# A change to a kernel

A Trainium2 kernel in Tile. Each change is traced through the code before it is run; then its result is given, and at the end why.

## The inputs

From the reference program:

~~~python
D_MODEL = 1024
BATCH = 1
SEQ = 256
DEPTH = 1
D_RNN = 1024
RNN_BLOCKS = 16
RNN_BW = D_RNN // RNN_BLOCKS
CONV_W = 4
LRU_C = 8.0
N_HEADS = 16
N_KV = 4
HEAD_DIM = 64
GROUP = N_HEADS // N_KV
WINDOW = 128
BLOCK_Q = 128
Q_DIM = N_HEADS * HEAD_DIM
KV_DIM = N_KV * HEAD_DIM
N_EXPERTS = 32
TOP_K = 4
D_FF = 1024
SWIGLU_LIMIT = 7.0
SWIGLU_ALPHA = 1.702
MOE_BLOCK = 128
EPS = 1e-6
SPLITS = (D_RNN, D_RNN, Q_DIM, KV_DIM, KV_DIM, D_MODEL, D_MODEL)
D_IN = sum(SPLITS)
kernel_name = "hybrid_rglru_swa_sink_moe_block"
_drawn_inputs = setup_inputs
def setup_inputs(seed: int = 0) -> dict:
    key = jax.random.key(seed)
    ks = jax.random.split(key, 24)
    f32 = jnp.float32
    L = DEPTH
    def nrm(k, shape, scale):
        return jax.random.normal(k, shape, f32) * scale
    def gain(k, shape):
        return 1.0 + 0.05 * jax.random.normal(k, shape, f32)
    u = jax.random.uniform(ks[12], (L, D_RNN), f32, 0.9, 0.999)
    sig = u ** (1.0 / LRU_C)
    rg_lambda = jnp.log(sig) - jnp.log1p(-sig)
    return {
        "x": nrm(ks[0], (BATCH, SEQ, D_MODEL), 1.0),
        "c": nrm(ks[1], (BATCH, D_MODEL), 1.0),
        "w_ada": nrm(ks[2], (L, D_MODEL, 6 * D_MODEL), 0.5 * D_MODEL ** -0.5),
        "b_ada": nrm(ks[3], (L, 6 * D_MODEL), 0.02),
        "norm_pre_mix": gain(ks[4], (L, D_MODEL)),
        "norm_post_mix": gain(ks[5], (L, D_MODEL)),
        "norm_pre_ffn": gain(ks[6], (L, D_MODEL)),
        "norm_post_ffn": gain(ks[7], (L, D_MODEL)),
        "w_in": nrm(ks[8], (L, D_MODEL, D_IN), D_MODEL ** -0.5),
        "b_in": nrm(ks[9], (L, D_IN), 0.02),
        "conv_w": nrm(ks[10], (L, CONV_W, D_RNN), CONV_W ** -0.5),
        "conv_b": nrm(ks[11], (L, D_RNN), 0.02),
        "rg_w_a": nrm(ks[13], (L, RNN_BLOCKS, RNN_BW, RNN_BW), RNN_BW ** -0.5),
        "rg_b_a": nrm(ks[14], (L, D_RNN), 0.02),
        "rg_w_x": nrm(ks[15], (L, RNN_BLOCKS, RNN_BW, RNN_BW), RNN_BW ** -0.5),
        "rg_b_x": nrm(ks[16], (L, D_RNN), 0.02),
        "rg_lambda": rg_lambda,
        "attn_sinks": nrm(ks[17], (L, N_HEADS), 0.5),
        "w_o_rnn": nrm(ks[18], (L, D_RNN, D_MODEL), D_RNN ** -0.5),
        "w_o_attn": nrm(ks[19], (L, Q_DIM, D_MODEL), Q_DIM ** -0.5),
        "w_out": nrm(ks[20], (L, D_MODEL, D_MODEL), D_MODEL ** -0.5),
        "router_w": nrm(ks[21], (L, D_MODEL, N_EXPERTS), D_MODEL ** -0.5),
        "router_b": nrm(ks[22], (L, N_EXPERTS), 0.01),
        "moe_w1": nrm(jax.random.fold_in(ks[23], 0), (L, N_EXPERTS, D_MODEL, 2 * D_FF), D_MODEL ** -0.5),
        "moe_b1": nrm(jax.random.fold_in(ks[23], 1), (L, N_EXPERTS, 2 * D_FF), 0.02),
        "moe_w2": nrm(jax.random.fold_in(ks[23], 2), (L, N_EXPERTS, D_FF, D_MODEL), D_FF ** -0.5),
        "moe_b2": nrm(jax.random.fold_in(ks[23], 3), (L, N_EXPERTS, D_MODEL), 0.02),
    }
def setup_inputs(seed=0):
    import zlib
    import numpy as np
    out = dict(_drawn_inputs(seed))
    spreads = {}
    factors = {'norm_post_ffn': 4.123,
     'rg_b_a': 8.0,
     'rg_b_x': 8.0,
     'attn_sinks': 4.331,
     'router_b': 3.359,
     'moe_b1': 8.0,
     'moe_b2': 8.0}
    for name, (base, spread) in spreads.items():
        noise = np.random.default_rng([zlib.crc32(name.encode()), seed]).standard_normal(out[name].shape)
        drawn = base * np.exp(spread * noise) if base else spread * noise
        out[name] = __import__('jax').numpy.asarray(drawn.astype(out[name].dtype))
    for name, factor in factors.items():
        out[name] = (out[name] * factor).astype(out[name].dtype)
    return out
~~~

## The kernel

This version passes the check below. Parts that the changes do not touch are left out, as marked.

~~~python
import math
from contextlib import ExitStack
import concourse.bass as bass
import concourse.tile as tile
from concourse import mybir
from concourse._compat import with_exitstack
F32 = mybir.dt.float32
F32R = mybir.dt.float32r
I32 = mybir.dt.int32
AF = mybir.ActivationFunctionType
OP = mybir.AluOpType
AX = mybir.AxisListType
ENG = mybir.EngineType
P = 128
D = 1024
S = 256
KC = D // P
NH = 16
E = 32
CAP = 64
ROUNDS = ((0, CAP), (64, 32), (96, 64), (160, 64), (224, 32))
EPS = 1e-6
LIMIT = 7.0
ALPHA = 1.702
RING = 16
AGAIN = 6
NEG = -1.0e30
ADA_WITH = {2: 2, 3: 2, 4: 1, 5: 1, 8: 1, 9: 1, 10: 1, 12: 1, 13: 1, 14: 1, 15: 1, 18: 1, 19: 1, 20: 1}
BIG = 3.0e38
VEC = {}
# ... lines 31 to 36 left out
NVEC = _o
ROWS = {"v": (0, 256), "sink": (256, 16), "rb": (272, 32)}
NROW = 304
@with_exitstack
def tile_hybrid_block(ctx: ExitStack, tc: tile.TileContext, x_in, c, vecs, rows, w_ada, w_g1, w_qk, w_v, w_gate,
                      w_bd, w_or, w_oa, w_o, w_router, w1, b1, w2, b2, out):
    nc = tc.nc
    consts = ctx.enter_context(tc.tile_pool(name="consts", bufs=1))
    big = ctx.enter_context(tc.tile_pool(name="big", bufs=1))
    ring = ctx.enter_context(tc.tile_pool(name="ring", bufs=RING))
    sm = ctx.enter_context(tc.tile_pool(name="sm", bufs=2))
    psum = ctx.enter_context(tc.tile_pool(name="psum", bufs=1, space=bass.MemoryType.PSUM))
    before_experts = ExitStack()
    tmp = before_experts.enter_context(tc.tile_pool(name="tmp", bufs=8))
    ctx.enter_context(tc.manual_schedule())
    def wtile(src, shape, queue=nc.sync):
        t = ring.tile([P] + list(shape), F32, name="w", tag="w")
        queue.dma_start(out=t, in_=src)
        return t
    def rtile(shape, name):
        return ring.tile([P] + list(shape), F32, name=name, tag="w")
    def t2(shape=(512,), parts=P, name="t2"):
        return tmp.tile([parts] + list(shape), F32, name=name, tag="t2")
    def bank(tag, shape=(512,), parts=P):
        return psum.tile([parts] + list(shape), F32, name="bank_" + tag, tag=tag, bufs={"p": 3, "a": 5}[tag])
    x = big.tile([P, 2, D], F32, name="x", tag="x")
# ... lines 63 to 67 left out
    wada = [ring.tile([P, 2, D], F32, name="w", tag="w")]
    for n in range(2):
        nc.sync.dma_start(out=wada[0][:, n], in_=w_ada[0, :, n])
    vec = consts.tile([P, NVEC], F32, name="vec")
    nc.scalar.dma_start(out=vec, in_=vecs)
    def v(name, j=None):
        o, w = VEC[name]
        return vec[:, o:o + w] if j is None else vec[:, o + j:o + j + 1]
    small = consts.tile([P, 8], F32, name="small")
# ... lines 77 to 84 left out
    lt = consts.tile([P, 4, 8], F32, name="lt")
# ... lines 86 to 90 left out
    ident = consts.tile([P, P], F32, name="ident")
    nc.vector.tensor_scalar(ident, diff, 0.0, None, op0=OP.is_equal)
    ada = consts.tile([P, 48], F32, name="ada")
    def ada_dot(wt, n, j):
        nc.vector.scalar_tensor_tensor(wt[:, n], wt[:, n], 1.0, sc_, op0=OP.mult, op1=OP.mult,
                                       accum_out=ada[:, j:j + 1])
    def rstd(ss, n):
        r = sm.tile([P, 2], F32, name="rs")
        nc.scalar.activation(r[:, :n], ss, AF.Sqrt, bias=eps, scale=1.0 / D)
        nc.vector.reciprocal(r[:, :n], r[:, :n])
        return r
# ... lines 102 to 112 left out
    scb = consts.tile([P, KC], F32, name="scb")
# ... lines 114 to 117 left out
    am = consts.tile([P, 2, KC], F32, name="am")
    xr = big.tile([P, KC, S + 3], F32, name="xr", tag="A")
    nc.vector.memset(xr[:, :, 0:3], 0.0)
    def split(w, pool=True):
        parts = []
        for h in range(2):
            t = ring.tile([P, 2, D], F32R, name="hl", tag="w")
            c_ = slice(h * D, (h + 1) * D)
            nc.scalar.activation(t[:, 0], w[:, c_], AF.Copy)
            (nc.gpsimd if h and pool else nc.vector).tensor_tensor(t[:, 1], w[:, c_], t[:, 0], op=OP.subtract)
            parts.append((t[:, 0], t[:, 1]))
        return parts
    def mm3(o, w, z, start, stop, **kw):
        nc.tensor.matmul(o, w[1], z[0], start=start, stop=False, **kw)
        nc.tensor.matmul(o, w[0], z[1], start=False, stop=False, **kw)
        nc.tensor.matmul(o, w[0], z[0], start=False, stop=stop, **kw)
    hTh = big.tile([P, KC, S], F32R, name="hTh", tag="h")
    hTl = ring.tile([P, KC, S], F32R, name="hTl", tag="w")
    def split_h(k):
        nc.scalar.activation(hTh[:, k], hT[k], AF.Copy)
        nc.vector.tensor_tensor(hTl[:, k], hT[k], hTh[:, k], op=OP.subtract)
    def lru_scales():
        z, q, p = lt[:, 0], lt[:, 1], lt[:, 2]
        nc.vector.tensor_scalar(q, z, 2.0, None, op0=OP.add)
        nc.vector.reciprocal(q, q)
        nc.vector.tensor_tensor(z, z, q, op=OP.mult)
        nc.vector.tensor_tensor(q, z, z, op=OP.mult)
        nc.vector.tensor_scalar(p, q, 1.0 / 17, None, op0=OP.mult)
        for n in (15, 13, 11, 9, 7, 5, 3):
            nc.vector.scalar_tensor_tensor(p, p, 1.0 / n, q, op0=OP.add, op1=OP.mult)
        nc.vector.scalar_tensor_tensor(p, p, 1.0, z, op0=OP.add, op1=OP.mult)
        nc.vector.tensor_scalar(q, v("lam"), -0.5, 0.0, op0=OP.mult, op1=OP.max)
        nc.vector.tensor_tensor(p, p, q, op=OP.add)
        nc.vector.tensor_scalar(lt[:, 3], p, -16.0, None, op0=OP.mult)
        nc.vector.tensor_scalar(z, p, 16.0, None, op0=OP.mult)
    g1b = [bank("p") for _ in range(3)] + [bank("a") for _ in range(5)]
    PLAIN = 1
    for k in range(KC):
        if k:
            wada.append(wtile(w_ada[k], (2, D)))
            ada_dot(wada[k], 0, k)
            ada_dot(wada[k], 1, 8 + k)
# ... lines 160 to 162 left out
        nc.vector.scalar_tensor_tensor(am[:, 0, k:k + 1], ada[:, 8 + k:9 + k], scb[:, k:k + 1], v("n_pre_mix", k),
                                       op0=OP.add, op1=OP.mult)
        nc.vector.tensor_tensor(am[:, 1, k:k + 1], ada[:, k:k + 1], vec[:, o_ + k:o_ + k + 1], op=OP.add)
        if k == 1:
            lru_scales()
        hT[k] = t2((S,), name="hT")
        nc.vector.tensor_scalar(hT[k], xnT[:, k], am[:, 0, k:k + 1], am[:, 1, k:k + 1], op0=OP.mult, op1=OP.add)
        if k >= PLAIN:
            whl = split(wt)
            split_h(k)
        for f in range(16):
            o = g1b[f // 2][:, (f % 2) * S:(f % 2 + 1) * S]
            fs = slice(f * P, (f + 1) * P)
            if k < PLAIN:
                nc.tensor.matmul(o, wt[:, fs], hT[k], start=k == 0 and f % 2 == 0, stop=False,
                                 skip_group_check=True)
            else:
                mm3(o, [t[:, f % 8 * P:(f % 8 + 1) * P] for t in whl[f // 8]], (hTh[:, k], hTl[:, k]), False, k == KC - 1, skip_group_check=True)
        if 4 <= k < 4 + PLAIN:
            split_h(k - 4)
    iota = consts.tile([P, S], F32, name="iota")
    nc.gpsimd.iota(iota, pattern=[[1, S]], base=0, channel_multiplier=0, allow_small_or_imprecise_dtypes=True)
    nd = t2((P + S,), name="nd")
    nd0, nd1 = nd[:, :P], nd[:, P:]
    nc.gpsimd.iota(nd0, pattern=[[1, P]], base=0, channel_multiplier=-1, allow_small_or_imprecise_dtypes=True)
    nc.gpsimd.affine_select(out=nd0, in_=nd0, pattern=[[-1, P]], compare_op=OP.is_ge, fill=NEG, base=0,
                            channel_multiplier=1)
    nc.gpsimd.iota(nd1, pattern=[[1, S]], base=-P, channel_multiplier=-1, allow_small_or_imprecise_dtypes=True)
    nc.gpsimd.affine_select(out=nd1, in_=nd1, pattern=[[-1, S]], compare_op=OP.is_ge, fill=NEG, base=P,
                            channel_multiplier=1)
    nc.gpsimd.affine_select(out=nd1, in_=nd1, pattern=[[1, S]], compare_op=OP.is_ge, fill=NEG, base=-1,
                            channel_multiplier=-1)
    gr = big.tile([P, KC, S], F32, name="gr", tag="gr")
    qT = big.tile([P, KC, S], F32, name="qT", tag="q")
    kT = big.tile([P, 2, S], F32, name="kT", tag="k")
    vv = big.tile([P, 2, S], F32, name="vv", tag="v")
    nc.vector.tensor_scalar(v("b_q"), v("b_q"), 0.125, None, op0=OP.mult)
    def mm_pair(w, z, mid, late=False):
        b = bank("p", (2, S))
        turns = [(n, k) for n in range(2) for k in range(KC)]
        if late:
            turns.sort(key=lambda nk: nk[1])
        for i, (n, k) in enumerate(turns):
            if i == KC:
                mid()
            mm3(b[:, n], [t[:, k * P:(k + 1) * P] for t in w[n]], [t[:, k] for t in z], k == 0 and (n == 0 or not late),
                k == KC - 1, skip_group_check=True)
        return b
    def mm_v(w, z, mid):
        mid()
        b = bank("p", (2, S))
        for t in range(2):
            for k in range(KC):
                mm3(b[:, t], [u[:, k, t * P:(t + 1) * P] for u in z],
                    [u[:, k % 4 * S:(k % 4 + 1) * S] for u in w[k // 4]], k == 0, k == KC - 1)
        return b
    def ev_k(b):
        for n in range(2):
            nc.scalar.activation(kT[:, n], b[:, n], AF.Identity, bias=v("b_k", n))
    def ev_q(i, b):
        for n in range(2):
            f = 2 * i + n
            nc.scalar.activation(qT[:, f], b[:, n], AF.Identity, bias=v("b_q", f), scale=0.125)
    def ev_v(b):
        nc.vector.tensor_tensor(vv, b, row[:, None, 0:256].to_broadcast([P, 2, S]), op=OP.add)
    mgate = {}
    def ev_gate(i, b):
        if i % 4 == 0:
            mgate[i // 4] = big.tile([P, KC, S], F32, name="mgate", tag="A" if i >= 4 else "sgr")
        for n in range(2):
            f = 2 * (i % 4) + n
            nc.scalar.activation(mgate[i // 4][:, f], b[:, n], AF.Sigmoid if i >= 4 else AF.Identity,
                                 bias=v("b_ga_r" if i >= 4 else "b_ga_a", f))
    late = {}
    def ada_run(j):
        for n in range(2):
            ada_dot(late[j], n, 2 * j + n)
    xcs, U = {}, {}
    def unit(u):
        if u not in U:
            t = rtile((4, 2, S), "rnn")
            U[u] = [t[:, i] for i in range(4)]
        return U[u]
    def conv_start(u):
        xc = xcs[u] = t2((2, S), name="xc")
        for n in range(2):
            f = 2 * u + n
            nc.scalar.activation(xc[:, n], xr[:, f, 0:S], AF.Identity, scale=v("cw0", f), bias=v("cb", f))
    def conv(u):
        xc = xcs[u]
        for n in range(2):
            f = 2 * u + n
            for w in range(1, 4):
                nc.vector.scalar_tensor_tensor(xc[:, n], xr[:, f, w:w + S], v(f"cw{w}", f), xc[:, n],
                                               op0=OP.mult, op1=OP.add)
    def rnn_mm(u):
        xc = xcs[u]
        ba, bx = bank("a", (2, S)), bank("a", (2, S))
        for n in range(2):
            f = 2 * u + n
            for i, b in enumerate((ba, bx)):
                for h in range(2):
                    hs = slice(h * 64, (h + 1) * 64)
                    nc.tensor.matmul(b[hs, n], wbd[hs, i, f], xc[hs, n], start=True, stop=True)
        return ba, bx
    def rnn_gates(u, bb):
        _, r_, i_, a_ = unit(u)
        for n in range(2):
            f = 2 * u + n
            nc.scalar.activation(r_[:, n], bb[0][:, n], AF.Sigmoid, bias=v("rba", f))
            nc.scalar.activation(i_[:, n], bb[1][:, n], AF.Sigmoid, bias=v("rbx", f))
        nc.gpsimd.tensor_tensor(i_, xcs[u], i_, op=OP.mult)
    def gelu(u):
        g = gr[:, 2 * u:2 * u + 2]
        z = unit(u)[0]
        nc.vector.tensor_tensor(z, g, g, op=OP.mult)
        nc.vector.tensor_scalar(z, z, 0.044715, 1.0, op0=OP.mult, op1=OP.add)
        nc.gpsimd.tensor_tensor(z, z, g, op=OP.mult)
    def gelu2(u):
        g, z = gr[:, 2 * u:2 * u + 2], unit(u)[0]
        nc.scalar.activation(z, z, AF.Sigmoid, scale=2.0 * math.sqrt(2.0 / math.pi))
        nc.gpsimd.tensor_tensor(g, z, g, op=OP.mult)
    def decay(u):
        y, r_, i_, a_ = U[u]
        for n in range(2):
            f = 2 * u + n
            nc.scalar.activation(a_[:, n], r_[:, n], AF.Exp, scale=lt[:, 3, f:f + 1])
            nc.scalar.activation(r_[:, n], r_[:, n], AF.Tanh, scale=lt[:, 0, f:f + 1])
    def decay2(u):
        y, r_, i_, a_ = U[u]
        z = t2((2, S))
        nc.vector.tensor_tensor(z, a_, a_, op=OP.mult)
        nc.vector.scalar_tensor_tensor(r_, z, 1.0, r_, op0=OP.add, op1=OP.mult)
    def mult_sqrt(u):
        nc.scalar.activation(U[u][1], U[u][1], AF.Sqrt)
    yr, ya = [], []
    def scan(u):
        y, r_, i_, a_ = U[u]
        nc.vector.memset(r_[:, :, 0:1], 1.0)
        nc.vector.tensor_tensor(i_, i_, r_, op=OP.mult)
        for n in range(2):
            nc.vector.tensor_tensor_scan(y[:, n], a_[:, n], i_[:, n], 0.0, op0=OP.mult, op1=OP.add)
        c_ = slice(2 * u, 2 * u + 2)
        nc.vector.tensor_tensor(y, gr[:, c_], y, op=OP.mult)
    def y_parts(u):
        y, c_ = U[u][0], slice(2 * u, 2 * u + 2)
        if not yr:
            yr.extend(ring.tile([P, KC, S], F32R, name="yr", tag="w") for _ in range(2))
        nc.scalar.activation(yr[0][:, c_], y, AF.Copy)
        nc.vector.tensor_tensor(yr[1][:, c_], y, yr[0][:, c_], op=OP.subtract)
    slopes = [2.0 ** (-8.0 * (h + 1) / NH) for h in range(NH)]
    STEPS = ((0, (0, 1, 2, 3)), (1, (0, 1)), (1, (2, 3)))
    hold, mxs, nms, ess, dens = {}, {}, {}, {}, {}
    def att_mm(pr, st):
        blk, gs = STEPS[st]
        n = P * (blk + 1)
        bb = [bank("a", (len(gs), n)) for _ in range(2)]
        for i, g in enumerate(gs):
            for half in range(2):
                hs = slice(half * 64, (half + 1) * 64)
                nc.tensor.matmul(bb[half][:, i], qT[hs, pr * 4 + g, blk * P:(blk + 1) * P], kT[hs, pr, 0:n],
                                 start=True, stop=True)
        return bb
    def att_tile(pr, half, blk, g0):
        return hold[pr, half][:, blk + g0 // 2].rearrange("p (g n) -> p g n", n=P * (blk + 1))
    def att_max(pr, st, bb):
        if st == 0:
            for half in range(2):
                hold[pr, half] = rtile((3, 512), "att")
            mxs[pr] = sm.tile([P, 2, 8], F32, name="mx")
        blk, gs = STEPS[st]
        n = P * (blk + 1)
        nd = nd0 if blk == 0 else nd1
        for half in range(2):
            t = att_tile(pr, half, blk, gs[0])
            for i, g in enumerate(gs):
                nc.vector.scalar_tensor_tensor(t[:, i], nd[:, :n], slopes[pr * 8 + half * 4 + g], bb[half][:, i],
                                               op0=OP.mult, op1=OP.add)
            nc.vector.tensor_reduce(mxs[pr][:, blk, half * 4 + gs[0]:half * 4 + gs[0] + len(gs)], t, axis=AX.X,
                                    op=OP.max)
        if st == 2:
            skp = row[:, None, 256 + 8 * pr:264 + 8 * pr].to_broadcast([P, 2, 8])
            nms[pr], ess[pr], dens[pr] = [sm.tile([P, 2, 8], F32, name=n_) for n_ in ("nm", "es", "den")]
            nc.vector.tensor_tensor(mxs[pr], mxs[pr], skp, op=OP.max)
            nc.vector.tensor_scalar(nms[pr], mxs[pr], -1.0, None, op0=OP.mult)
            nc.vector.tensor_tensor(ess[pr], nms[pr], skp, op=OP.add)
    def att_exp(pr, half):
        if half == 0:
            nc.scalar.activation(ess[pr], ess[pr], AF.Exp)
        for blk, gs in STEPS:
            t = att_tile(pr, half, blk, gs[0])
            for i, g in enumerate(gs):
                h = half * 4 + g
                nc.scalar.activation(t[:, i], t[:, i], AF.Exp, bias=nms[pr][:, blk, h:h + 1],
                                     accum_out=dens[pr][:, blk, h:h + 1])
    def att_norm(pr, half):
        den = dens[pr][:, :, half * 4:half * 4 + 4]
        nc.vector.tensor_tensor(den, den, ess[pr][:, :, half * 4:half * 4 + 4], op=OP.add)
        nc.vector.reciprocal(den, den)
        for blk, gs in STEPS:
            t = att_tile(pr, half, blk, gs[0])
            nc.gpsimd.tensor_tensor(t, t, den[:, blk, gs[0]:gs[0] + len(gs), None].to_broadcast(list(t.shape)),
                                    op=OP.mult)
    pTs = {}
    def att_turn(pr, blk, kbs):
        for kb in kbs:
            for half in range(2):
                b = bank("a", (4, P))
                for g in range(4):
                    t = att_tile(pr, half, blk, 0 if blk == 0 else g // 2 * 2)
                    gi = g if blk == 0 else g % 2
                    nc.tensor.transpose(b[:, g], t[:, gi, kb * P:(kb + 1) * P], ident)
                pT = pTs[kb, half] = t2((4, P))
                if half == 0:
                    nc.scalar.activation(pT, b, AF.Copy)
                else:
                    nc.vector.tensor_copy(pT, b)
    def att_apply(pr, blk):
# ... lines 381 to 386 left out
        if not ya:
            ya.append(big.tile([P, KC, S], F32R, name="ya", tag="q"))
            ya.append(ring.tile([P, KC, S], F32R, name="ya", tag="w"))
        hi, lo = [t[:, pr * 4:pr * 4 + 4, blk * P:(blk + 1) * P] for t in ya]
        nc.scalar.activation(hi, o, AF.Copy)
        nc.vector.tensor_tensor(lo, o, hi, op=OP.subtract)
    W = [w_qk[i] for i in range(5)] + [w_v] + [w_gate[i] for i in range(8)]
    W += [w_oa[i] for i in range(4)] + [w_or[i] for i in range(4)] + [w_o[i] for i in range(4)]
    NW = len(W)
    w_in_, whl = {}, {}
    loads, rest = [], [*range(8, 12), *range(16, 20), *range(12, 16), *range(20, 24)]
    for i in range(NW):
        loads.append(("w", i))
        for _ in range(ADA_WITH.get(i - 1, 0)):
            loads.append(("a", rest.pop(0)))
    assert not rest
    def load_until(i):
        while loads and (i is None or ("w", i) in loads or loads[0][0] == "a"):
            kind, m = loads.pop(0)
            if kind == "a":
                late[m] = wtile(w_ada[m], (2, D))
            else:
                w_in_[m] = wtile(W[m], (2048,))
    late_work = []
    def AHEAD(i):
        return 2 if i < 12 else 3 if i < 15 else 4
    def step(i, ev, mid=lambda: None):
        if i + 1 < NW:
            whl[i + 1] = split(w_in_[i + 1], i < 24)
        for f in late_work:
            f()
        load_until(min(i + AHEAD(i), NW - 1))
        z = (hTh, hTl) if i < 14 else ya if i < 18 else yr
        if i >= 22:
            late_work.clear()
            return
        b = mm_v(whl.pop(i), z, mid) if i == 5 else mm_pair(whl.pop(i), z, mid, i in (14, 18))
        late_work[:] = [lambda: ev(b)]
    nxt_ada = [m for _, m in loads if _ == "a"]
    def adas(n=1):
        for _ in range(n):
            ada_run(nxt_ada.pop(0))
    load_until(1)
    row = consts.tile([P, NROW], F32, name="row")
    nc.sync.dma_start(out=cb, in_=w_bd)
    nc.sync.dma_start(out=row, in_=bass.AP(tensor=rows.tensor, offset=rows.offset, ap=[[0, P], [1, NROW]]))
    rw = consts.tile([P, KC, E], F32, name="rw")
# ... lines 434 to 440 left out
    for f in range(8):
        b_ = g1b[4 + f // 2][:, (f % 2) * S:(f % 2 + 1) * S]
        nc.vector.tensor_scalar(gr[:, f], b_, v("b_gr", f), None, op0=OP.add)
    conv_start(0)
    conv_start(1)
# ... lines 446 to 449 left out
    bb = rnn_mm(0)
# ... lines 451 to 454 left out
    bb = rnn_mm(1)
    s0 = []
    step(3, lambda b: ev_q(2, b), lambda: s0.append(att_mm(0, 0)))
    rnn_gates(1, bb)
    gelu2(0)
# ... lines 460 to 475 left out
    s1 = []
    step(6, lambda b: ev_gate(0, b), lambda: s1.append(att_mm(1, 1)))
    att_norm(0, 0)
    att_exp(0, 1)
# ... lines 480 to 498 left out
    bb = rnn_mm(2)
# ... lines 500 to 514 left out
    bb = rnn_mm(3)
# ... lines 516 to 525 left out
    mg = big.tile([P, KC, S], F32, name="mg", tag="h")
    mgp = []
    def merge_a(i, b):
        c_ = slice(2 * i, 2 * i + 2)
        nc.vector.tensor_tensor(mg[:, c_], mgate[0][:, c_], b, op=OP.mult)
    def merge_r(i, b):
        if not mgp:
            mgp.extend(big.tile([P, KC, S], F32R, name="mgp", tag=tag) for tag in ("sgr", "gr"))
        c_ = slice(2 * i, 2 * i + 2)
        t = t2((2, S))
        nc.vector.tensor_tensor(t, mgate[1][:, c_], b, op=OP.mult)
        nc.vector.tensor_tensor(mg[:, c_], mg[:, c_], t, op=OP.add)
        nc.scalar.activation(mgp[0][:, c_], mg[:, c_], AF.Copy)
        nc.vector.tensor_tensor(mgp[1][:, c_], mg[:, c_], mgp[0][:, c_], op=OP.subtract)
    step(14, lambda b: merge_a(0, b))
# ... lines 541 to 561 left out
    step(21, lambda b: merge_r(3, b))
    nc.vector.tensor_tensor(ada[:, 16:48], ada[:, 16:48], vec[:, o_ + 16:o_ + 48], op=OP.add)
    gm, a2, gf, sh2 = ada[:, 16:24], ada[:, 32:40], ada[:, 40:48], ada[:, 24:32]
    nc.vector.tensor_tensor(gm, gm, v("n_post_mix"), op=OP.mult)
    nc.vector.scalar_tensor_tensor(a2, a2, 1.0, v("n_pre_ffn"), op0=OP.add, op1=OP.mult)
    nc.vector.tensor_tensor(gf, gf, v("n_post_ffn"), op=OP.mult)
    def spread(dst, col):
        for i in range(2):
            b = bank("p")
            for n in range(4):
                k = 4 * i + n
                nc.tensor.transpose(b[:, n * P:(n + 1) * P], col[:, k:k + 1].to_broadcast([P, P]), ident)
            nc.scalar.activation(dst(i), b, AF.Copy)
    rws = big.tile([P, 2, D], F32, name="rws", tag="h")
    b2s = [big.tile([E, 512], F32, name="b2s", tag=tag) for tag in ("k", "v")]
    for i in range(2):
        nc.scalar.dma_start(out=b2s[i], in_=b2[:, i * 512:(i + 1) * 512])
    b1s = consts.tile([P, 512], F32, name="b1s")
    nc.scalar.dma_start(out=b1s, in_=b1)
    counts_ = t2((2, P), name="before")
    before, ones = counts_[:, 0], counts_[:, 1]
    nc.gpsimd.iota(before, pattern=[[1, P]], base=0, channel_multiplier=-1, allow_small_or_imprecise_dtypes=True)
    nc.vector.tensor_scalar(before, before, 0.0, None, op0=OP.is_gt)
    nc.vector.memset(ones, 1.0)
    ht = big.tile([P, 2, D], F32, name="ht", tag="q")
    h2T = big.tile([P, 2, KC, P], F32, name="h2T", tag="A")
    lg = consts.tile([P, 2, E + 4], F32, name="lg")
    nc.gpsimd.memset(lg[:, :, E:], -BIG)
    top = consts.tile([P, 2, 8], F32, name="top")
    mk = consts.tile([P, 2, E + 4], F32, name="mk")
    gate = consts.tile([P, 2, E], F32, name="gate")
    gslot = consts.tile([P, 3], F32, name="gslot")
    mask = consts.tile([P, 2, E], F32, name="mask")
    pos = consts.tile([P, 2, E], F32, name="pos")
    sums = consts.tile([P, 2, 4], F32, name="sums")
    cnt = consts.tile([1, E], I32, name="cnt")
    mixb = {(t, h): bank("a") for t in range(2) for h in range(2)}
    def halves(h):
        return slice(h * 512, (h + 1) * 512)
    def w_out(t, ks):
        for k in ks:
            w = whl[22 + k // 2][k % 2]
            for h in range(2):
                mm3(mixb[t, h], [m_[:, k, t * P:(t + 1) * P] for m_ in mgp], [w_[:, halves(h)] for w_ in w], k == 0,
                    k == KC - 1)
    def square(src, t, i):
        j = t2()
        nc.scalar.activation(j, src, AF.Square, accum_out=sums[:, t, i:i + 1])
    def first_half(t, i):
        part = sm.tile([P, 1], F32, name="part")
        nc.vector.tensor_scalar(part, sums[:, t, i:i + 1], 1.0 / D, EPS, op0=OP.mult, op1=OP.add)
        return part
    def rstd2(t, i, part=None):
        part = first_half(t, i) if part is None else part
        r = sm.tile([P, 1], F32, name="rs2")
        nc.scalar.activation(r, sums[:, t, i + 1:i + 2], AF.Sqrt, bias=part, scale=1.0 / D)
        nc.vector.reciprocal(r, r)
        return r
    def residual(t, mid=lambda: None):
        m = [t2() for _ in range(2)]
        for h in range(2):
            square(mixb[t, h], t, h)
            nc.vector.tensor_tensor(m[h], mixb[t, h], rws[:, 0, halves(h)], op=OP.mult)
        mid()
        r = rstd2(t, 0)
        for h in range(2):
            s = halves(h)
            nc.vector.scalar_tensor_tensor(x[:, t, s], m[h], r, x[:, t, s], op0=OP.mult, op1=OP.add)
            square(x[:, t, s], t, 2 + h)
            (nc.gpsimd if h else nc.vector).tensor_tensor(ht[:, t, s], x[:, t, s], rws[:, 1, s], op=OP.mult)
    def norm2(t, mid=lambda: None):
        part = first_half(t, 2)
        mid()
        r = rstd2(t, 2, part)
        nc.vector.tensor_scalar(ht[:, t, halves(0)], ht[:, t, halves(0)], r, None, op0=OP.mult)
        nc.scalar.activation(ht[:, t, halves(1)], ht[:, t, halves(1)], AF.Copy, scale=r)
    def turn_h2(t):
        for h in range(2):
            b = bank("p", (4, P))
            for n in range(4):
                nc.tensor.transpose(b[:, n], ht[:, t, (4 * h + n) * P:(4 * h + n + 1) * P], ident)
            if h == 0:
                nc.vector.tensor_copy(h2T[:, t, 0:4], b)
            else:
                nc.scalar.activation(h2T[:, t, 4:8], b, AF.Copy)
    def shifts():
        b = bank("p", (E,))
        for k in range(KC):
            nc.tensor.matmul(b, sh2[:, k:k + 1].to_broadcast([P, P]), rw[:, k], start=k == 0, stop=k == KC - 1)
        nc.vector.tensor_tensor(row[:, 272:304], row[:, 272:304], b, op=OP.add)
    def logits(t):
        lb = bank("p", (E,))
        for k in range(KC):
            nc.tensor.matmul(lb, h2T[:, t, k], rw[:, k], start=k == 0, stop=k == KC - 1)
        return lb
    def choose(t, lb):
        nc.vector.tensor_tensor(lg[:, t, :E], lb, row[:, 272:304], op=OP.add)
        nc.vector.max(out=top[:, t], in_=lg[:, t, :E])
        nc.vector.tensor_scalar(nv[:, t:t + 1], top[:, t, 0:1], -1.0, None, op0=OP.mult)
        nc.vector.memset(top[:, t, 4:8], -BIG)
        nc.vector.match_replace(out=mk[:, t], in_to_replace=top[:, t], in_values=lg[:, t], imm_value=BIG)
        nc.vector.tensor_scalar(mask[:, t], mk[:, t, :E], 1.0e38, None, op0=OP.is_ge)
    def number(t):
        pb = bank("p", (E,))
        nc.tensor.matmul(pb, before, mask[:, t], start=True, stop=t == 0)
        if t:
            nc.tensor.matmul(pb, ones, mask[:, 0], start=False, stop=True)
        nc.vector.scalar_tensor_tensor(pos[:, t], pb, 1.0, mask[:, t], op0=OP.add, op1=OP.mult)
        nc.vector.tensor_scalar(pos[:, t], pos[:, t], -1.0, None, op0=OP.add)
    def weigh():
        for t in range(2):
            nc.scalar.activation(gate[:, t], lg[:, t, :E], AF.Exp, bias=nv[:, t:t + 1])
        for t in range(2):
            nc.vector.scalar_tensor_tensor(gate[:, t], gate[:, t], 1.0, mask[:, t], op0=OP.mult, op1=OP.mult,
                                           accum_out=den_g[:, t:t + 1])
        nc.vector.reciprocal(den_g, den_g)
        for t in range(2):
            nc.vector.tensor_scalar(gate[:, t], gate[:, t], den_g[:, t:t + 1], None, op0=OP.mult)
    xgs = {}
    def slots(b, t, out):
        nc.vector.tensor_tensor(out, iota[:, None, 0:CAP].to_broadcast([P, 4, CAP]),
                                pos[:, t, 4 * b:4 * b + 4, None].to_broadcast([P, 4, CAP]), op=OP.is_equal)
    def gather(b, i, ts=range(2), ps=None):
        if b not in xgs:
# ... lines 686 to 688 left out
            xgs[b] = (big.tile([P, KC, 4, CAP], F32, name="xg", tag="A" if b % 2 else "gr"), pms)
# ... lines 690 to 692 left out
        for n in range(2):
            f = 2 * i + n
            for t in ts:
                nc.tensor.matmul(ps[:, n], ht[:, t, f * P:(f + 1) * P], pms[:, t].rearrange("p a b -> p (a b)"),
                                 start=t == 0 and n == 0 if len(ts) == 1 else t == 0, stop=t == 1,
                                 skip_group_check=len(ts) == 1)
        if ts[-1] == 1:
# ... lines 700 to 703 left out
    for i in range(22, 26):
# ... lines 705 to 708 left out
        if i == 22:
            shifts()
            spread(lambda i: rws[:, 0, halves(i)], gm)
        if i == 23:
            spread(lambda i: rws[:, 1, halves(i)], a2)
            nc.scalar.activation(warm, eps, AF.Sqrt)
    order = [(E // 2 + i) % E for i in range(E)]
# ... lines 716 to 741 left out
    most = consts.tile([1, 1], I32, name="most")
    nc.vector.tensor_reduce(most, cnt[:, at_end[0]:at_end[-1] + 1], axis=AX.X, op=OP.max)
    xgs[b0] = (big.tile([P, KC, 4, CAP], F32, name="xg", tag="A" if b0 % 2 else "gr"), pm0)
    before_experts.close()
    tmp2 = ctx.enter_context(tc.tile_pool(name="tmp2", bufs=1))
    def t3(tag, shape=(512,)):
        return tmp2.tile([P] + list(shape), F32, name=tag, tag=tag, bufs=1)
    def shape(r):
        s0, w = ROUNDS[r]
        return s0, w, P // w, D // (P // w)
    def gather1(e, r):
        s0, w, q_, n_ = shape(r)
        pms = t3("s", (2, w))
        for t in range(2):
            nc.vector.tensor_scalar(pms[:, t], iota[:, s0:s0 + w], pos[:, t, e:e + 1], None, op0=OP.is_equal)
        ps = bank("p", (n_,))
        for t in range(2):
            for q in range(q_):
                nc.tensor.matmul(ps[q * w:(q + 1) * w], pms[:, t], ht[:, t, q * n_:(q + 1) * n_], start=t == 0, stop=t == 1)
        xs = t3("ys", (n_,))
        nc.scalar.activation(xs, ps, AF.Copy)
        j_ = n_ // P
        xg = t3("aT", (j_, q_, w))
        nc.vector.tensor_tensor(xg, turned(xs).rearrange("p j (q s) -> p j q s", q=q_),
                                sh2.rearrange("p (q j) -> p j q", q=q_)[:, :, :, None].to_broadcast([P, j_, q_, w]),
                                op=OP.add)
        return xg
    def first(e, xk, w1t, ks=range(KC), bb=None, r=0):
        _, w, q_, n_ = shape(r)
        bb = bb or (bank("a"), bank("a"))
        for k in ks:
            if k == KC - 1:
                for i, o in enumerate(bb):
                    for q in range(q_):
                        c0 = 4 * e + 2 * i + q * n_ // 512
                        nc.tensor.matmul(o[q * w:(q + 1) * w, :n_], ident[:, c0:c0 + 1].to_broadcast([P, w]),
                                         b1s[:, q * n_ % 512:q * n_ % 512 + n_], start=False, stop=False)
            for i, o in enumerate(bb):
                for q in range(q_):
                    c0 = i * D + q * n_
                    nc.tensor.matmul(o[q * w:(q + 1) * w, :n_], xk(k), w1t[k][:, c0:c0 + n_], start=k == 0,
                                     stop=k == KC - 1)
        return bb
    def swiglu(bb, r=0):
        n_ = shape(r)[3]
        g, l = [b[:, :n_] for b in bb]
        gl, s, li = t3("gl", (n_,)), t3("s", (n_,)), t3("ys" if r else "li", (n_,))
        nc.vector.tensor_scalar(gl, g, LIMIT, None, op0=OP.min)
        nc.scalar.activation(s, gl, AF.Sigmoid, scale=ALPHA)
        nc.vector.tensor_scalar(li, l, LIMIT, -LIMIT, op0=OP.min, op1=OP.max)
        nc.vector.scalar_tensor_tensor(li, li, 1.0, gl, op0=OP.add, op1=OP.mult)
        nc.vector.tensor_tensor(li, li, s, op=OP.mult)
        return li
    def turned(li):
        n = li.shape[-1] // P
        ps = bank("p", (n, P))
        for j in range(n):
            nc.tensor.transpose(ps[:, j], li[:, j * P:(j + 1) * P], ident)
        return ps
    def turn(li, aT):
        nc.scalar.activation(aT, turned(li), AF.Copy)
    def marks(e, r):
        s0, w, q_, _ = shape(r)
        pg = t3("pg1" if r else "pg", (2, q_, w))
        for t in range(2):
            nc.vector.tensor_scalar(pg[:, t], iota[:, None, s0:s0 + w].to_broadcast([P, q_, w]), pos[:, t, e:e + 1], None,
                                    op0=OP.is_equal)
        return pg
    def spots(e, pg, r=0, tag=None):
        ps = bank("p", (S + 1,))
        for t in range(2):
            nc.tensor.transpose(ps[:, t * P:(t + 1) * P], pg[:, t].rearrange("p a b -> p (a b)"), ident)
        for t in range(2):
            nc.tensor.matmul(ps[:, S:], pg[:, t].rearrange("p a b -> p (a b)"), gate[:, t, e:e + 1], start=t == 0,
                             stop=t == 1)
        i = 2 if tag else int(r > 0)
        G = tmp2.tile([P, S], F32R, name="G", tag=tag or ("G", "G1")[i], bufs=1)
        g = gslot[:, i:i + 1]
        nc.scalar.activation(G, ps[:, :S], AF.Copy)
        nc.scalar.activation(g, ps[:, S:], AF.Copy)
        return G, g
    def second(aT, w2t, G, ks=range(KC), y=None, r=0):
        _, w, q_, n_ = shape(r)
        y = y or bank("a")
        j_ = n_ // P
        for k in ks:
            lhs = aT[:, k % j_, k // j_ * w:(k // j_ + 1) * w]
            for q in range(q_):
                nc.tensor.matmul(y[q * w:(q + 1) * w, :n_], lhs, w2t[k // 2][:, k % 2, q * n_:(q + 1) * n_],
                                 start=k == 0, stop=k == KC - 1)
        if ks[-1] < KC - 1:
            return y
        hi, lo = [tmp2.tile([P, n_], F32R, name="ys", tag=tag, bufs=1) for tag in ("ys", "gl")]
        nc.scalar.activation(hi, y[:, :n_], AF.Copy, scale=G[1])
        nc.vector.scalar_tensor_tensor(lo, y[:, :n_], G[1], hi, op0=OP.mult, op1=OP.subtract)
        return hi, lo
    def combine(G, ys, r=0):
        _, w, q_, n_ = shape(r)
        for t in range(2):
            for q in range(q_):
                b, qs = bank("p", (n_,)), slice(q * w, (q + 1) * w)
                for i in (1, 0):
                    nc.tensor.matmul(b, G[0][qs, t * P:(t + 1) * P], ys[i][qs], start=i == 1, stop=i == 0)
                d = ff[:, t, q * n_:(q + 1) * n_]
                nc.vector.tensor_tensor(d, d, b, op=OP.add)
    def gates_turned():
        ps = bank("p", (S,), E)
        for t in range(2):
            nc.tensor.transpose(ps[:, t * P:(t + 1) * P], gate[:, t], ident)
        gT = t3("pm", (S,))
        nc.vector.tensor_copy(gT[:E], ps)
        return gT
    def bias2(gT):
        for t in range(2):
            for h in range(2):
                b = bank("p")
                nc.tensor.matmul(b, gT[:E, t * P:(t + 1) * P], b2s[h], start=True, stop=True)
                nc.scalar.activation(ff[:, t, halves(h)], b, AF.Copy)
    engines = [ENG.PE, ENG.Activation, ENG.DVE]
    def more(n, r, body):
        with tc.If(n > ROUNDS[r][0]):
            body(r)
            if r + 1 < len(ROUNDS):
                more(n, r + 1, body)
    def w1_load(e, spaces=()):
        ts = []
        for k in range(KC):
            if k < KC - len(spaces):
                ts.append(wtile(w1[e, k], (2 * D,)))
            else:
                t = big.tile([P, 2 * D], F32, name="w", tag=spaces[k - KC])
                nc.sync.dma_start(out=t, in_=w1[e, k])
                ts.append(t)
        return ts
    def w2_load(e):
        return [wtile(w2[e, k], (2, D)) for k in range(4)]
    def first_more(e, r, w1t):
        if r == 1:
            spare[:] = [bank("a"), bank("a")]
        x1 = gather1(e, r)
        first(e, lambda k: x1[:, k % x1.shape[1], k // x1.shape[1]], w1t, bb=spare, r=r)
        turn(swiglu(spare, r), held[e % 2, r])
    def second_more(e, r, w2t):
        G = spots(e, marks(e, r), r)
        combine(G, second(held[e % 2, r], w2t, G, r=r), r)
    held, act, num, w1ts, w2ts, spare = {}, {}, {}, {}, {}, []
    e = order[0]
    w1ts[e] = w1_load(e)
    bb = None
    xk = lambda e: lambda k: xgs[e // 4][0][:, k, e % 4]
    gather(b0, 0, (1,), pss[0])
    gather(b0, 1, (1,), pss[1])
    bb = first(e, xk(e), w1ts[e], range(0, 2))
    gather(b0, 2, (1,), pss[2])
    bb = first(e, xk(e), w1ts[e], range(2, 4), bb)
    gather(b0, 3, (1,), pss[3])
    bb = first(e, xk(e), w1ts[e], range(4, 8), bb)
    weigh()
    act[e] = swiglu(bb)
    def note(e):
        num[e] = nc.values_load(cnt[:, e:e + 1], engines=engines, min_val=0, max_val=S,
                                skip_runtime_bounds_check_because="a count of the tokens")
    for n in range(1, E - 1):
        p_, e = order[n - 1], order[n]
        if n == 1:
            gT = gates_turned()
        pg = marks(p_, 0)
        w1ts[e] = w1_load(e, ("sgr", "h", "A") if n == 1 else ())
        bb = first(e, xk(e), w1ts[e])
        if n >= AGAIN:
            note(e)
            more(num[e], 1, lambda r: first_more(e, r, w1ts[e]))
        w2ts[p_] = w2_load(p_)
        aT = t3("aT", (4, P))
        turn(act[p_], aT)
        G = spots(p_, pg)
        act[e] = swiglu(bb)
        if n == 1:
            ff = big.tile([P, 2, D], F32, name="ff", tag="h")
            bias2(gT)
            halls = [big.tile([P, 4, P], F32, name="held", tag=tag) for tag in "kv"]
            hall = big.tile([P, 4, 4, P], F32, name="held", tag="sgr")
            halls += [hall[:, i] for i in range(4)]
            for i in range(2):
                held.update({(i, 2): halls[i], (i, 3): halls[2 + i], (i, 1): halls[4 + i][:, 0:2],
                             (i, 4): halls[4 + i][:, 2:4]})
        if n > AGAIN:
            more(num[p_], 1, lambda r: second_more(p_, r, w2ts[p_]))
        ys = second(aT, w2ts[p_], G)
        if n < E - 4:
            for i in (0, 1) if n == 1 else (n % 4,):
                gather(order[n - n % 4 + 4] // 4, i)
        combine(G, ys)
    p_, e = order[-2:]
    w1ts[e], w2ts[p_], w2ts[e] = w1_load(e), w2_load(p_), w2_load(e)
    pg = marks(p_, 0)
    aT = t3("pm", (4, P))
    turn(act[p_], aT)
    G = spots(p_, pg)
    pg = marks(e, 0)
    bb = first(e, xk(e), w1ts[e])
    act[e] = swiglu(bb)
    every = engines + [ENG.SP]
    some = nc.values_load(most, engines=every, min_val=0, max_val=S,
                          skip_runtime_bounds_check_because="a count of the tokens")
    with tc.If(some > CAP):
        note(e)
        more(num[e], 1, lambda r: first_more(e, r, w1ts[e]))
        flat = w1ts[e]
        wt = [w.rearrange("p (a b) -> p a b", a=2) for w in flat[:4]]
        for f in order[:AGAIN]:
            again = nc.values_load(cnt[:, f:f + 1], engines=every, min_val=0, max_val=S,
                                   skip_runtime_bounds_check_because="a count of the tokens")
            with tc.If(again > CAP):
                for k in range(KC):
                    nc.scalar.dma_start(out=flat[k], in_=w1[f, k])
                first_more(f, 1, flat)
                more(again, 2, lambda r: first_more(f, r, flat))
                for k in range(4):
                    nc.scalar.dma_start(out=wt[k], in_=w2[f, k])
                second_more(f, 1, wt)
                more(again, 2, lambda r: second_more(f, r, wt))
        more(num[p_], 1, lambda r: second_more(p_, r, w2ts[p_]))
        more(num[e], 1, lambda r: second_more(e, r, w2ts[e]))
    nc.scalar.activation(warm, eps, AF.Sqrt)
    y = second(aT, w2ts[p_], G, range(0, 2), bank("p"))
    aT_e = t3("aT", (4, P))
    turn(act[e], aT_e)
    G_e = spots(e, pg, tag="li")
    gfr = rtile((2, 512), "gfr")
    spread(lambda i: gfr[:, i], gf)
    y = second(aT, w2ts[p_], G, range(2, 4), y)
    fb = {(t, h): bank("a") for t in range(2) for h in range(2)}
    for (t, h), b in fb.items():
        nc.tensor.matmul(b, ident, ff[:, t, halves(h)], start=True, stop=False, skip_group_check=True)
    def combine_last(G, ys, stop):
        for i in range(2):
            for (t, h), b in fb.items():
                qs = slice(h * CAP, (h + 1) * CAP)
                nc.tensor.matmul(b, G[0][qs, t * P:(t + 1) * P], ys[i][qs], start=False, stop=stop and i == 1,
                                 skip_group_check=True)
    ys = second(aT, w2ts[p_], G, range(4, 8), y)
    y = second(aT_e, w2ts[e], G_e, range(0, 2), bank("p"))
    combine_last(G, ys, False)
    combine_last(G_e, second(aT_e, w2ts[e], G_e, range(2, 8), y), True)
    os, junk = [rtile((2, 2, 512), n_) for n_ in ("os", "junk")]
    def out_square(t, h):
        nc.scalar.activation(junk[:, t, h], fb[t, h], AF.Square, accum_out=sums[:, t, h:h + 1])
    def out_gain(t, h):
        nc.vector.tensor_tensor(os[:, t, h], fb[t, h], gfr[:, h], op=OP.mult)
    def out_add(t, h, r):
        o = os[:, t, h]
        nc.vector.scalar_tensor_tensor(o, o, r, x[:, t, halves(h)], op0=OP.mult, op1=OP.add)
        (nc.scalar if t and h else nc.sync).dma_start(out=out[t * P:(t + 1) * P, halves(h)], in_=o)
    out_square(0, 0)
    out_gain(0, 0)
    out_square(0, 1)
    out_gain(0, 1)
    part = first_half(0, 0)
    out_square(1, 0)
    out_gain(1, 0)
    r0 = rstd2(0, 0, part)
    out_square(1, 1)
    out_add(0, 0, r0)
    out_add(0, 1, r0)
    out_gain(1, 1)
    r1_ = rstd2(1, 0)
    out_add(1, 0, r1_)
    out_add(1, 1, r1_)
def kernel(**inputs):
    import numpy as np
    import concourse.bacc as bacc
    from concourse.bass_utils import run_bass_kernel_spmd
    a = {k: np.asarray(z)[0] if k != "c" else np.asarray(z) for k, z in inputs.items()}
    def cols(z):
        return z.reshape(-1, P).T
    heads = []
    for pr in range(2):
        for g in range(4):
            heads += [8 * pr + g, 8 * pr + 4 + g]
    perm = np.concatenate([np.arange(h * 64, h * 64 + 64) for h in heads])
    w_in, b_in = a["w_in"], a["b_in"]
    cut = np.cumsum([0, D, D, D, 256, 256, D, D])
    wi = [w_in[:, cut[i]:cut[i + 1]] for i in range(7)]
    bi = [b_in[cut[i]:cut[i + 1]] for i in range(7)]
    wi[2], bi[2] = wi[2][:, perm], bi[2][perm]
    def pairs(w):
        n = w.shape[1] // 256
        return w.reshape(KC, P, n, 2, P).transpose(2, 1, 3, 0, 4)
    ada_order = [j for k in range(8) for j in (k, 8 + k)] + list(range(16, 48))
    w_ada = a["w_ada"].T.reshape(48, P, D)[ada_order].reshape(24, 2, P, D).transpose(0, 2, 1, 3)
    vecs = np.concatenate([cols(z) for z in (
        a["b_ada"], a["norm_pre_mix"], a["norm_post_mix"], a["norm_pre_ffn"], a["norm_post_ffn"],
        bi[0], bi[1], bi[2], bi[3], bi[5], bi[6], a["conv_w"][0], a["conv_w"][1], a["conv_w"][2], a["conv_w"][3],
        a["conv_b"], a["rg_b_a"], a["rg_b_x"], a["rg_lambda"])], axis=1)
    rows = np.concatenate([bi[4], a["attn_sinks"], a["router_b"]])[None]
    bd = np.stack([a[n].reshape(KC, 2, 64, 64).transpose(1, 2, 0, 3).reshape(P, KC, 64)
                   for n in ("rg_w_a", "rg_w_x")], axis=1).reshape(P, D)
    apart = lambda z: np.concatenate([z[..., 0::2], z[..., 1::2]], axis=-1)
    arrays = {
        "x": a["x"].reshape(2, P, D).transpose(1, 0, 2),
        "c": a["c"],
        "vecs": vecs,
        "rows": rows,
        "w_ada": w_ada,
        "w_g1": np.concatenate([wi[0], wi[1]], axis=1).reshape(KC, P, 2048),
        "w_qk": np.concatenate([pairs(wi[3]), pairs(wi[2])], axis=0),
        "w_v": wi[4].reshape(KC, P, S).transpose(1, 0, 2),
        "w_gate": np.concatenate([pairs(wi[6]), pairs(wi[5])], axis=0),
        "w_bd": bd,
# ... lines 1052 to 1060 left out
    arrays = {f"in_{k}_dram": np.ascontiguousarray(z) for k, z in arrays.items()}
    nc = bacc.Bacc("TRN2", target_bir_lowering=False, num_devices=1)
    args = [nc.dram_tensor(k, z.shape, F32, kind="ExternalInput").ap() for k, z in arrays.items()]
    args.append(nc.dram_tensor("out_0_dram", (S, D), F32, kind="ExternalOutput").ap())
# ... lines 1065 to 1069 left out
~~~

## The check

Each version is built for the chip and then run in the instruction-level simulator with its race detector on. The run must end, and the outputs must be finite and agree with the reference within bounds. A version can fail by a data race, a semaphore race, a deadlock, NaN or inf, wrong values, a read of memory that it has not written, or a refusal by the build. The simulator fills memory that was never written with NaN and refuses most reads of bytes that still belong to an earlier tile. Tile gives a tile its slot at its first write; tiles of one tag take their slots in the order in which the code first writes them, while other ready work may be reordered; a deadlock over slots is found when the kernel is built. The race detector takes semaphore waits and drains, with what follows from them, as order. Queue order serves between TensorE's matmuls and transposes, except in the row-tile case below; on another engine it does not order a compute instruction's write after an earlier compute instruction's read, whatever the distance. It also counts as data races, when nothing orders them, two engines on one PSUM bank and 32-partition quadrant, reads included; two matmuls from different row tiles of one tiling mode into one bank and quadrant; and two Pool instructions in which different Q7 cores both read or both write the same 16 partitions, the cores being counted from each operand's start partition. A wait on an engine's compute instruction covers its earlier compute instructions. Most reads of SBUF or PSUM bytes last written under another tensor's name are refused, padding included.

## Change 1, to the kernel above

~~~diff
--- before.py
+++ after.py
@@ -876,15 +876,15 @@
     def w2_load(e):
         return [wtile(w2[e, k], (2, D)) for k in range(4)]
     def first_more(e, r, w1t):
-        if r == 1:
+        if r == 1 and not shared:
             spare[:] = [bank("a"), bank("a")]
         x1 = gather1(e, r)
         first(e, lambda k: x1[:, k % x1.shape[1], k // x1.shape[1]], w1t, bb=spare, r=r)
         turn(swiglu(spare, r), held[e % 2, r])
     def second_more(e, r, w2t):
         G = spots(e, marks(e, r), r)
-        combine(G, second(held[e % 2, r], w2t, G, r=r), r)
-    held, act, num, w1ts, w2ts, spare = {}, {}, {}, {}, {}, []
+        combine(G, second(held[e % 2, r], w2t, G, y=shared[0] if shared else None, r=r), r)
+    held, act, num, w1ts, w2ts, spare, shared = {}, {}, {}, {}, {}, [], []
     e = order[0]
     w1ts[e] = w1_load(e)
     bb = None
@@ -940,11 +940,12 @@
     G = spots(p_, pg)
     pg = marks(e, 0)
     bb = first(e, xk(e), w1ts[e])
-    act[e] = swiglu(bb)
     every = engines + [ENG.SP]
     some = nc.values_load(most, engines=every, min_val=0, max_val=S,
                           skip_runtime_bounds_check_because="a count of the tokens")
     with tc.If(some > CAP):
+        spare[:] = [bank("a"), bank("a")]
+        shared.append(bank("a"))
         note(e)
         more(num[e], 1, lambda r: first_more(e, r, w1ts[e]))
         flat = w1ts[e]
@@ -963,6 +964,7 @@
                 more(again, 2, lambda r: second_more(f, r, wt))
         more(num[p_], 1, lambda r: second_more(p_, r, w2ts[p_]))
         more(num[e], 1, lambda r: second_more(e, r, w2ts[e]))
+    act[e] = swiglu(bb)
     nc.scalar.activation(warm, eps, AF.Sqrt)
     y = second(aT, w2ts[p_], G, range(0, 2), bank("p"))
     aT_e = t3("aT", (4, P))
@@ -989,9 +991,13 @@
         nc.scalar.activation(junk[:, t, h], fb[t, h], AF.Square, accum_out=sums[:, t, h:h + 1])
     def out_gain(t, h):
         nc.vector.tensor_tensor(os[:, t, h], fb[t, h], gfr[:, h], op=OP.mult)
-    def out_add(t, h, r):
+    def out_add(t, h, r, vector=True):
         o = os[:, t, h]
-        nc.vector.scalar_tensor_tensor(o, o, r, x[:, t, halves(h)], op0=OP.mult, op1=OP.add)
+        if vector:
+            nc.vector.scalar_tensor_tensor(o, o, r, x[:, t, halves(h)], op0=OP.mult, op1=OP.add)
+        else:
+            nc.scalar.activation(o, o, AF.Copy, scale=r)
+            nc.gpsimd.tensor_tensor(o, o, x[:, t, halves(h)], op=OP.add)
         (nc.scalar if t and h else nc.sync).dma_start(out=out[t * P:(t + 1) * P, halves(h)], in_=o)
     out_square(0, 0)
     out_gain(0, 0)
@@ -1003,7 +1009,7 @@
     r0 = rstd2(0, 0, part)
     out_square(1, 1)
     out_add(0, 0, r0)
-    out_add(0, 1, r0)
+    out_add(0, 1, r0, False)
     out_gain(1, 1)
     r1_ = rstd2(1, 0)
     out_add(1, 0, r1_)
~~~

### Trace

1. The hunks in order, without judgement.
 - `first_more`: new `spare` banks only when `r == 1 and not shared`. PSUM tag "a".
 - `second_more`: passes `y=shared[0] if shared else None` to `second`. Tag "a".
 - Initialisation: a new empty list `shared`.
 - Tail: `act[e] = swiglu(bb)` leaves its place before `some`. Tags "gl", "s", "li", and the two banks of `bb`.
 - Inside `tc.If(some > CAP)`: `spare[:] = [bank("a"), bank("a")]` and `shared.append(bank("a"))`.
 - After the If: `act[e] = swiglu(bb)`.
 - `out_add`: a `vector` flag. With False it runs a ScalarE Copy with `scale=r`, then a Pool add, both on `os[:, t, h]`.
 - The call `out_add(0, 1, r0, False)`.

2. When are the flags evaluated? `shared` is a Python list read while the code is traced. For n = 1 to 30 it is empty, so `first_more` at r = 1 makes two banks and `second_more` passes None, giving `y = y or bank("a")` as before. It becomes nonempty only after `shared.append(bank("a"))` in the tail. Every `first_more` and `second_more` traced in that If therefore sees the fixed banks. `first_more` passes the same list object `spare`, which holds two tiles, so `bb = bb or (...)` keeps it.

3. Do five "a" slots suffice? `bank` gives tag "a" `bufs` 5. At the If, `bb` holds 2, and its last reader is now `swiglu(bb)` after the If. Inside, `spare` takes 2 and `shared[0]` takes 1, which makes 5. Is there a sixth request inside? `first_more` calls `gather1`, which uses `bank("p", ...)`, and `turned`, which also uses "p". `second` receives y. `spots` and `combine` use "p". No sixth "a" request exists.

4. Do older "a" tiles still hold slots there? The last loop trip, n = 30, makes `bb`, its `spare`, the y of `second_more` and the y of `second`. Its `bb` is read by `swiglu(bb)` of that trip, `spare` by `swiglu(spare, r)`, and each y by the `hi`/`lo` lines. All of these readers precede the tail If in code order. `gather` is partly left out, but it is called only for `n < E - 4`, so not at n = 28 to 30. The three remaining slots become free with no reader that waits on the If, so no cycle arises.

5. What comes after the If? `fb` asks for four "a" banks. Its first writes are the `nc.tensor.matmul(b, ident, ff...)` lines, after `swiglu(bb)` has read `bb` through `tensor_scalar(gl, g, ...)` and `tensor_scalar(li, l, ...)`. `turn(act[e], aT_e)` also sits between. The partial sums before that use `bank("p")`. At most four are live out of five: no deadlock here either.

6. Can a tile be first written in one nested If and used in a sibling? `spare` may be first written under `more(num[e], 1, ...)` and again under `tc.If(again > CAP)`. The kernel already does this with `held`: `halls` are first written by `turn(swiglu(spare, r), held[e % 2, r])` in one If and read by `second_more` in another. For the new tiles the bytes are rewritten before each read within the same branch, so an untaken earlier branch leaves nothing missing.

7. Are all bytes rewritten in each round? For r = 1, w = 32, q_ = 4, n_ = 256: `o[q * w:(q + 1) * w, :n_]` covers four quadrants of 32 partitions and columns 0 to 255. `swiglu` reads `b[:, :n_]`, exactly those. For r = 2, w = 64, q_ = 2, n_ = 512: partitions 0 to 63 and 64 to 127, all 512 columns. For r = 4 the sizes repeat r = 1. The k = 0 matmul of each q has `start=True`. The Trainium skill's PSUM page says that this clears the bits over the bank and the quadrants written and overwrites, so stale sums from an earlier expert do not enter. Different q lie in different quadrants, so one start does not clear another group. `shared[0]` in `second` uses the same split with `start=k == 0`.

8. Is reuse of `spare` and `shared[0]` ordered? The next expert's matmuls overwrite banks that VectorE read in `swiglu`, or that ScalarE and VectorE read for `hi` and `lo`. Each is an access to the same tile, so Tile records the write-after-read dependency and emits the wait. Reusing one tile instead of a fresh one changes a slot release wait into such a dependency. The banks of `bb` are other slots, so no conflict comes from its longer life.

9. Is `bb` read after the If with a proper wait? In the loop, `bb = first(...)` precedes `more(num[e], 1, ...)` and `act[e] = swiglu(bb)` follows it. The tail now has that same shape: PE before an If, VectorE after it. The dependency is on the tile `bb`, whose writes lie outside the If.

10. Do single-buffer tags collide because `swiglu` moved?
 - "gl" and "s": uses in the If are `swiglu(spare, r)`, `gather1` and `second`, all finished with by code order before the moved call. Later `second` takes "ys" and "gl" for `hi` and `lo`, after gl was read for `li`.
 - "li": in the If, r > 0 takes `"ys" if r else "li"`, so "li" is untouched. `act[p_]` was consumed by `turn(act[p_], aT)` earlier. `G_e = spots(e, pg, tag="li")` comes after `turn(act[e], aT_e)`.
 - Values across the If: `aT` in "pm", `G` in "G", `pg` in "pg". The If uses "aT", "G1" and "pg1", and gslot column 1 while G holds column 0.
 No tile is displaced before its reader.

11. Does anything in the If read `act[e]`? It uses `held`, `w1ts`, `w2ts` and `spare`. The first reader is `turn(act[e], aT_e)`, after the new place, so the name is defined.

12. Is the new `out_add` branch legal? `activation(o, o, AF.Copy, scale=r)` takes a [P, 1] scale, as `norm2` does with `scale=r`. The Trainium skill allows per-partition pointer scales on ScalarE. `nc.gpsimd.tensor_tensor(o, o, x[...])` has all operands in SBUF: `os` comes from `rtile`, `x` from `big`. Pool touches no PSUM here.

13. Is the order complete for `os[:, 0, 1]`? `out_gain(0, 1)` writes on VectorE, ScalarE scales in place, Pool adds in place, and the sync DMA reads, since `nc.scalar if t and h else nc.sync` gives sync for t = 0. These are four accesses to one tile on four queues, each with a tracked dependency. `r0` is written by `rstd2(0, 0, part)`; "rs2" has two buffers and `r1_` takes the other. Pool operands start at partition 0, so core k keeps its own 16 partitions.

14. Values: (gain product × r0) + x is the same expression, and its bytes match the old [P, 512] piece. `swiglu(bb)` computes the same numbers at a later point.

15. Weighing. No printed line yields a fault. The riskiest new access is VectorE's read of `bb` after the If, with all five "a" slots held inside it. It is closed by `combine`, `gather1` and `turned` using only "p" banks, and by `y=shared[0]` preventing a sixth request. Residual doubt lies in `spare` living across sibling Ifs, for which `held` is the supporting pattern. The forecast is a pass.

Verdict before the run: it passes the check (chance of passing: 85 in 100).

### Result

The version passed the check.

## Why change 1 passed

A near version deadlocked:

~~~text
DeadlockException: Deadlock detected!
Tile bank_a_22067 (needed by I-22060, BassTileConditionalBlock from kernel.py::946) is waiting for a slot of tag 'a' of pool 'psum' (bufs=5); only 2 of that tag's slots are held (by bank_a_22016, bank_a_22017), but this control-flow block can't start until as many are free as its body uses.
If the tiles on a line above must be live at the same time, raise bufs= for their tag or give some of them another tag.
  line 1069, in kernel: with tile.TileContext(nc) as tc:
~~~

From that version to this one:

~~~diff
--- before.py
+++ after.py
@@ -877,5 +877,5 @@
         return [wtile(w2[e, k], (2, D)) for k in range(4)]
     def first_more(e, r, w1t):
-        if r == 1:
+        if r == 1 and not shared:
             spare[:] = [bank("a"), bank("a")]
         x1 = gather1(e, r)
@@ -884,6 +884,6 @@
     def second_more(e, r, w2t):
         G = spots(e, marks(e, r), r)
-        combine(G, second(held[e % 2, r], w2t, G, r=r), r)
-    held, act, num, w1ts, w2ts, spare = {}, {}, {}, {}, {}, []
+        combine(G, second(held[e % 2, r], w2t, G, y=shared[0] if shared else None, r=r), r)
+    held, act, num, w1ts, w2ts, spare, shared = {}, {}, {}, {}, {}, [], []
     e = order[0]
     w1ts[e] = w1_load(e)
@@ -945,4 +945,6 @@
                           skip_runtime_bounds_check_because="a count of the tokens")
     with tc.If(some > CAP):
+        spare[:] = [bank("a"), bank("a")]
+        shared.append(bank("a"))
         note(e)
         more(num[e], 1, lambda r: first_more(e, r, w1ts[e]))
~~~

The riskiest place is slot supply for PSUM tag "a" at `with tc.If(some > CAP)`. The change moves `act[e] = swiglu(bb)` behind that block, so the two banks of `bb` stay held across it, and 5 - 2 = 3 slots remain.

The rule comes from the near version's message: a control-flow block "can't start until as many are free as its body uses". That message names two held slots, `bank_a_22016` and `bank_a_22017` (likely `bb`), and a conditional block that needs another (`kernel.py::946`, which the last hunk of the diff shows to be this If).

By the printed diff, the near version kept `if r == 1:` and passed no `y`. Its body therefore created 7 pairs in `first_more` and 32 sums in `second_more`, 46 tiles in all. How the builder condenses these to a slot demand is not printed; it exceeded the three free. The block waited for `bb`, whose reader comes after the block.

Here `spare[:] = [bank("a"), bank("a")]` and `shared.append(bank("a"))` make three tiles. `not shared` and `y=shared[0] if shared else None` stop every further "a" request, so 2 + 3 = 5 fits `bufs`. Before the change, `swiglu(bb)` preceded the block, so `bb` did not have to outlive it.

Reuse stays sound because each round's first matmul has `start=k == 0`, and Tile orders the accesses of different engines to one tile, while queue order serves between the matmuls.

On a chip. No chip run of this version is shown, and a pass in the simulator leaves that open.

The trace in hindsight. The forecast was right. Step 3 decided it: `bb` 2, `spare` 2, `shared[0]` 1, and no sixth request. It asked for the right count without stating the message's rule that the block waits for its whole demand before starting.

One false detail: step 4 says `gather` "is called only for `n < E - 4`". Four calls, such as `gather(b0, 0, (1,), pss[0])`, stand before the loop. The conclusion that none falls in trips 28 to 30 holds.

Step 4 touches the partly left-out `gather`, though its call site in the loop is printed; the left-out lines before the loop may hold more calls.

The result settles step 15's doubt about `spare` across sibling Ifs for this check, as well as the ScalarE and Pool path in `out_add`.

To carry over. When a reader of PSUM banks is moved behind a Tile conditional block, add the banks then held to the slots that the block's body demands and compare the sum with `bufs`. Tiles that the body creates afresh add to that demand, though not one slot each: the kernel before the change created the same 46 in this body and passed with 5 slots.
